# A change to a kernel

A Trainium2 kernel in raw Bass. Each change is traced through the code before it is run; then its result is given, and at the end why.

## The inputs

From the reference program:

~~~python
D_MODEL = 1024
BATCH = 1
SEQ = 1024
DEPTH = 2
CHUNK = 64
CONV_WIDTH = 512
CONV_GROUPS = 8
CONV_K = 3
RWKV_WIDTH = 512
RWKV_HEAD = 64
RWKV_HEADS = RWKV_WIDTH // RWKV_HEAD
D_DECAY_LORA = 64
D_AAA_LORA = 64
D_GATE_LORA = 128
A_COLS = 3 * CONV_WIDTH
RWKV_COLS = 3 * RWKV_WIDTH + D_DECAY_LORA + D_AAA_LORA + D_GATE_LORA
EVEN_IN_COLS = A_COLS + RWKV_COLS
EVEN_MIX_WIDTH = CONV_WIDTH + RWKV_WIDTH
N_HEADS = 16
N_KV_HEADS = 2
GROUP = N_HEADS // N_KV_HEADS
HEAD_DIM = 64
WINDOW = 128
WINDOW_CHUNKS = WINDOW // CHUNK
BAND = WINDOW_CHUNKS * CHUNK
QKV_COLS = (N_HEADS + 2 * N_KV_HEADS) * HEAD_DIM
D_FF = 4 * D_MODEL
EPS = 1e-6
LNX_EPS = 64e-5
NEG_INF = -1e30
N_EVEN = (DEPTH + 1) // 2
N_ODD = DEPTH // 2
kernel_name = "hybrid_conv_rwkv7_swa_sink_encoder"
_drawn_inputs = setup_inputs
def setup_inputs(seed: int = 0) -> dict:
    key = jax.random.key(seed)
    ks = jax.random.split(key, 32)
    nrm = lambda k, shape, scale: jax.random.normal(k, shape, jnp.float32) * scale
    d = D_MODEL
    return {
        "x": nrm(ks[0], (BATCH, SEQ, d), 1.0),
        "norm_mix": 1.0 + nrm(ks[1], (DEPTH, d), 0.02),
        "norm_mlp": 1.0 + nrm(ks[2], (DEPTH, d), 0.02),
        "mlp_up": nrm(ks[3], (DEPTH, d, D_FF), d ** -0.5),
        "mlp_down": nrm(ks[4], (DEPTH, D_FF, d), D_FF ** -0.5),
        "w_in_ab": nrm(ks[5], (N_EVEN, d, EVEN_IN_COLS), d ** -0.5),
        "conv_w": nrm(ks[6], (N_EVEN, CONV_K, CONV_WIDTH), CONV_K ** -0.5),
        "shift_mu": jax.random.uniform(ks[7], (N_EVEN, RWKV_COLS), jnp.float32),
        "w0": jax.random.uniform(ks[8], (N_EVEN, RWKV_WIDTH), jnp.float32, -3.0, 1.0),
        "w_decay2": nrm(ks[9], (N_EVEN, D_DECAY_LORA, RWKV_WIDTH), 0.5 * D_DECAY_LORA ** -0.5),
        "a0": nrm(ks[10], (N_EVEN, RWKV_WIDTH), 0.1),
        "w_aaa2": nrm(ks[11], (N_EVEN, D_AAA_LORA, RWKV_WIDTH), 0.5 * D_AAA_LORA ** -0.5),
        "w_gate2": nrm(ks[12], (N_EVEN, D_GATE_LORA, RWKV_WIDTH), D_GATE_LORA ** -0.5),
        "k_k": 0.85 + nrm(ks[13], (N_EVEN, RWKV_WIDTH), 0.05),
        "k_a": 1.0 + nrm(ks[14], (N_EVEN, RWKV_WIDTH), 0.05),
        "r_k": nrm(ks[15], (N_EVEN, RWKV_HEADS, RWKV_HEAD), 0.1),
        "lnx_w": 1.0 + nrm(ks[16], (N_EVEN, RWKV_WIDTH), 0.02),
        "lnx_b": nrm(ks[17], (N_EVEN, RWKV_WIDTH), 0.02),
        "w_out_ab": nrm(ks[18], (N_EVEN, EVEN_MIX_WIDTH, d), EVEN_MIX_WIDTH ** -0.5),
        "w_qkv": nrm(ks[19], (N_ODD, d, QKV_COLS), d ** -0.5),
        "q_gain": 1.0 + nrm(ks[20], (N_ODD, HEAD_DIM), 0.02),
        "k_gain": 1.0 + nrm(ks[21], (N_ODD, HEAD_DIM), 0.02),
        "sinks": nrm(ks[22], (N_ODD, N_HEADS), 0.5),
        "w_o": nrm(ks[23], (N_ODD, N_HEADS * HEAD_DIM, d), (N_HEADS * HEAD_DIM) ** -0.5),
    }
def setup_inputs(seed=0):
    import zlib
    import numpy as np
    out = dict(_drawn_inputs(seed))
    spreads = {}
    factors = {'w_decay2': 3.162,
     'a0': 3.376,
     'k_k': 8.0,
     'k_a': 3.184,
     'lnx_w': 8.0,
     'lnx_b': 8.0,
     'q_gain': 8.0,
     'k_gain': 8.0,
     'sinks': 4.662}
    for name, (base, spread) in spreads.items():
        noise = np.random.default_rng([zlib.crc32(name.encode()), seed]).standard_normal(out[name].shape)
        drawn = base * np.exp(spread * noise) if base else spread * noise
        out[name] = __import__('jax').numpy.asarray(drawn.astype(out[name].dtype))
    for name, factor in factors.items():
        out[name] = (out[name] * factor).astype(out[name].dtype)
    return out
~~~

## The kernel

This version passes the check below. Parts that the changes do not touch are left out, as marked.

~~~python
from contextlib import ExitStack
import numpy as np
import concourse.bass as bass
from concourse import mybir
from concourse.alu_op_type import AluOpType as ALU
ACT = mybir.ActivationFunctionType
AXX = mybir.AxisListType.X
F32 = mybir.dt.float32
F32R = mybir.dt.float32r
P = 128
D = 1024
S = 1024
KD = D // P
HALF = 512
NT = S // P
RH = 64
# ... lines 17 to 23 left out
WIN = 192
# ... lines 25 to 33 left out
STAGE = {"in": (0, 0), "out": (26, 26), "mlp0": (34, 34), "qkv": (98, 130), "wo": (108, 140),
# ... lines 35 to 38 left out
H_FILL = {"in": 0, "out": 1, "mlp0": 2, "qkv": 3, "wo": 4, "mlp1": 5}
def shape_constants():
# ... lines 41 to 61 left out
    first = seen & (key >= RH)
    c[:, C_DIST + WIN:C_END] = np.where(first, dist, np.float32(1e34))
    return c
def hybrid_trunk(nc, x, norm_mix, norm_mlp, mlp_up, mlp_down, w_in_ab, conv_w, shift_mu, w0,
                 w_decay2, a0, w_aaa2, w_gate2, k_k, k_a, r_k, lnx_w, lnx_b, w_out_ab, w_qkv,
                 q_gain, k_gain, sinks, w_o, consts, out):
    ya_dram = nc.dram_tensor("ya_spill", (4, P, S), F32).ap()
    base = 16512
    def at(name, shape, kb, dt=F32):
        return nc.alloc_sbuf_tensor_at(name, [P] + shape, dt, offset=base + int(kb * 1024))
    X = at("residual", [KD, S], 0)
    Hh = at("h_hi", [KD, S], 32, F32R)
    Hl = at("h_lo", [KD, S], 64, F32R)
    WR = at("w_raw", [2, 1024], 96)
    WH = at("w_hi", [2, 1024], 104, F32R)
    WL = at("w_lo", [2, 1024], 112, F32R)
    ACh = at("mlp_hi", [GF, S], 120, F32R)
    ACl = at("mlp_lo", [GF, S], 136, F32R)
    RKV = at("rkv", [12, S], 120)
# ... lines 81 to 109 left out
    XLC = at("diag_x", [MASKED, 8, 32], 176)
    NTRK = at("nt_rk", [8, 2, P], 80)
    TIT = at("tri_inv_t", [8, P], 88)
    ZZ = at("z_part", [4 * P], 92)
# ... lines 114 to 120 stand in the diff
    Q = at("q_then_o", [KD, S], 120)
    K2 = at("k_zero_padded", [NKV, 2, S + RH], 152)
    VP = at("v_padded", [S + 2 * RH], 169.5)
    QR = at("head_roots", [2 * NT], 188.75)
# ... lines 125 to 132 left out
    with ExitStack() as ctx:
        PS = ctx.enter_context(nc.psum_tensor("ps", [P, 8, HALF], F32))
# ... lines 135 to 137 left out
        w_hi, w_lo = sem("w_hi_done"), sem("w_lo_done")
        acc_done = sem("acc_done")
        acc_free = [sem("acc_free0"), sem("acc_free1")]
        h_hi, h_lo = sem("h_hi_done"), sem("h_lo_done")
# ... lines 142 to 158 left out
        def acc(a_slot, half=None):
            return (PS[:, 2 * a_slot:2 * a_slot + 2, :] if half is None
                    else PS[:, 2 * a_slot + half, :])
        def acc2(a_slot):
            return acc(a_slot).rearrange("p b n -> p (b n)")
# ... lines 164 to 169 left out
        def load_unit(sp, slot, u, src, k=8):
            sp.wait_ge(w_lo, u + 1)
            sp.dma_start(WR[:, slot].rearrange("p (k n) -> p k n", k=k), src).then_inc(w_load[slot], 16)
        def split_hi(act, slot, n, need):
            act.wait_ge(w_load[slot], 16 * n + 16)
            act.wait_ge(acc_done, need)
            nc.scalar.copy(WH[:, slot], WR[:, slot]).then_inc(w_hi, 1)
        def split_lo(dve, slot, u):
            dve.wait_ge(w_hi, u + 1)
            nc.vector.tensor_tensor(WL[:, slot], WR[:, slot], WH[:, slot].bitcast(F32),
                                    ALU.subtract).then_inc(w_lo, 1)
        def load_stage(sp, name, src, units):
            u0, _ = STAGE[name]
            with sp.Fori(0, units // 2) as i:
                for j in range(2):
                    load_unit(sp, j, u0 + 2 * i + j, src[:, :, bass.ds((2 * i + j) * P, P)])
        def load_mlp(sp, l):
            u0, _ = STAGE[f"mlp{l}"]
            with sp.Fori(0, NG) as g:
                for j in range(4):
                    load_unit(sp, j % 2, u0 + 8 * g + j, wup[l][:, :, bass.ds(g * 512 + j * P, P)])
                for d in range(4):
                    src = wdn[l][bass.ds(g, 1)].rearrange("a p k n -> p (a k) n")
                    load_unit(sp, d % 2, u0 + 8 * g + 4 + d, src[:, :, 256 * d:256 * d + 256], k=4)
        def product(t, slot, a_slot, a_half, u, nk, step, off, xh, xl, ready=None, new_unit=True, between=None):
            if new_unit:
                t.wait_ge(w_lo, u + 3)
            t.wait_ge(acc_free[a_slot], a_half + 1)
            for k in range(nk):
                if between and k in between:
                    between[k]()
                if ready is not None:
                    t.wait_ge(ready[0], ready[1] + k + 1)
                w_h = WH[:, slot, k * step + off:k * step + off + P]
                w_l = WL[:, slot, k * step + off:k * step + off + P]
                for ww, xx in ((w_h, xh), (w_h, xl), (w_l, xh)):
                    first, last = k == 0 and ww is w_h and xx is xh, k == nk - 1 and ww is w_l
                    for half in range(2):
                        m = nc.tensor.matmul(acc(a_slot, half), ww,
                                             xx[:, k, half * HALF:(half + 1) * HALF],
                                             start=first, stop=last)
            m.then_inc(acc_done, 1)
        def dense_pe(t, name, units):
            u0, a0_ = STAGE[name]
            fill = H_FILL[name]
            with t.Fori(0, units // 2) as i:
                for j in range(2):
                    product(t, j, j, a0_ // 2 + i, u0 + 2 * i + j, 8, P, 0, Hh, Hl,
# ... lines 218 to 223 stand in the diff
            for tile in range(NT):
                m = nc.tensor.transpose(bank(4 + 2 * (k % 2) + tile // 4)[:, tile % 4],
                                        X[:, k, tile * P:tile * P + P], ident)
            m.then_inc(out_tr, 1)
        acc_banks67 = PS[:, 6:8, :].rearrange("p b n -> p (b n)")
        def mlp_pe(t, l):
            u0, a0_ = STAGE[f"mlp{l}"]
            def first_pair(g, after):
                t.wait_ge(w_lo, u0 + 8 * g + 4 + 3)
                t.wait_ge(acc_free[0], a0_ // 2 + 6 * g + 3)
                for n, (m, k) in enumerate(((0, 0), (0, 1), (0, 2), (1, 0), (1, 1), (0, 3), (1, 2), (1, 3))):
                    if n < 3 or k == 3:
                        t.wait_ge(act_lo, 4 * NG * l + 4 * g + 2 + k)
                    if n == 3:
                        t.wait_ge(acc_free[1], a0_ // 2 + 6 * g + 3)
                    if after and (m, k) == (1, 3):
                        after(t, 0)
                    w_h = WH[:, 0, k * 256 + P * m:k * 256 + P * m + P]
                    w_l = WL[:, 0, k * 256 + P * m:k * 256 + P * m + P]
                    for ww, xx in ((w_h, ACh), (w_h, ACl), (w_l, ACh)):
                        first, last = k == 0 and ww is w_h and xx is ACh, k == 3 and ww is w_l
                        for half in range(2):
                            i = nc.tensor.matmul(acc(m, half), ww, xx[:, k, half * HALF:(half + 1) * HALF],
                                                 start=first, stop=last)
                    if k == 3:
                        i.then_inc(acc_done, 1)
            def group(g, between, after=None):
                for j in range(4):
                    product(t, j % 2, j % 2, a0_ // 2 + 6 * g + j // 2, u0 + 8 * g + j, 8, P, 0,
                            Hh, Hl, ready=(h_lo, 8 * H_FILL[f"mlp{l}"]) if j == 0 else None,
                            between=between if j == 0 else None)
                first_pair(g, after)
                for m in range(2, 8):
                    product(t, m // 2 % 2, m % 2, a0_ // 2 + 6 * g + 2 + m // 2, u0 + 8 * g + 4 + m // 2,
# ... lines 258 to 260 left out
            with t.Fori(1, NG - l) as g:
# ... lines 262 to 270 left out
        def chunk_done(engine, name, k):
            a_next = STAGE[name][1] if name in STAGE else A_END
            engine.wait_ge(acc_free[k % 2], (a_next - 8 + k) // 2 + 2)
        def residual_done(engine, name):
            chunk_done(engine, name, KD - 1)
        def norm_pool(pool, name):
            base = 13 * (NORMS[name] - 1)
            TT = nc.gpsimd.tensor_tensor
            for k in range(KD - 1):
# ... lines 280 to 282 left out
                TT((ST1 if k else ST2)[:, 0:S], X[:, k], X[:, k], ALU.mult).then_inc(sq_pool, 1)
                if k:
                    pool.wait_ge(sq_pool, base + 2 * k)
                    TT(ST2[:, 0:S], ST2[:, 0:S], ST1[:, 0:S], ALU.add).then_inc(sq_pool, 1)
        def norm_act(act, name, row):
            n, f = NORMS[name], H_FILL[name]
            act.wait_ge(acc_done, STAGE[name][1] + 2)
            for k in range(KD):
                chunk_done(act, name, k)
                nc.scalar.activation(Hh[:, k], X[:, k], ACT.Copy, scale=VT[:, row + k:row + k + 1]).then_inc(h_hi, 1)
                if k == 0:
                    chunk_done(act, name, KD - 1)
                    nc.scalar.activation(ST0[:, 0:S], X[:, KD - 1], ACT.Square).then_inc(sq_last, 1)
# ... lines 296 to 307 left out
        def norm_dve(dve, name, row):
            n, f = NORMS[name], H_FILL[name]
            for k in range(KD):
                dve.wait_ge(h_hi, 8 * f + k + 1)
                nc.vector.scalar_tensor_tensor(Hl[:, k], X[:, k], VT[:, row + k:row + k + 1],
                                               Hh[:, k].bitcast(F32), ALU.mult, ALU.subtract).then_inc(h_lo, 1)
                if k == 0:
                    dve.wait_ge(sq_last, n)
                    dve.wait_ge(sq_pool, 13 * n)
                    nc.vector.tensor_tensor(ST2[:, 0:S], ST2[:, 0:S], ST0[:, 0:S], ALU.add).then_inc(ss_add, 1)
# ... lines 318 to 337 left out
        def scale_out(dve, dst, slot):
            nc.vector.tensor_tensor(dst, acc2(slot), RI[:, :], ALU.mult).then_inc(acc_free[slot], 1)
        def h_lo_split(dve, f, k, src, pos=None):
            pos = k if pos is None else pos
            dve.wait_ge(h_hi, 8 * f + pos + 1)
            nc.vector.tensor_tensor(Hl[:, k], src, Hh[:, k].bitcast(F32), ALU.subtract).then_inc(h_lo, 1)
        relu_sq, act_hi = sem("relu_squared"), sem("mlp_hi_done")
        def mlp_act(act, l, g, last=False):
            u0, a0_ = STAGE[f"mlp{l}"]
            ag, n = a0_ + 12 * g, 4 * NG * l + 4 * g
            need = [None, ag + 2, ag + 3, ag + 4, ag + 5, ag + 6, ag + 8, ag + 10, ag + 13]
            for j in range(8):
                if not (last and j == 7):
                    split_hi(act, (j + 1) % 2, u0 // 2 + 4 * g + (j + 1) // 2, need[j + 1])
                if j < 4:
                    act.wait_ge(acc_free[j % 2], a0_ // 2 + 6 * g + j // 2 + 2)
# ... lines 354 to 356 left out
                if last and j == 5:
# ... lines 358 to 365 left out
        def mlp_dve(dve, l, g, last=False):
            u0, a0_ = STAGE[f"mlp{l}"]
            ag, n = a0_ + 12 * g, 4 * NG * l + 4 * g
            for j in range(8):
                if not (last and j == 7):
                    split_lo(dve, (j + 1) % 2, u0 + 8 * g + j + 1)
                if j < 4:
                    dve.wait_ge(acc_done, ag + j + 3)
                    nc.vector.scalar_tensor_tensor(ST0[:, 0:S], acc2(j % 2), 0.0, RI[:, :], ALU.max, ALU.mult)\
                        .then_inc(acc_free[j % 2], 1)
                    dve.wait_ge(act_hi, n + j + 1)
                    nc.vector.tensor_tensor(ACl[:, j], ST1[:, 0:S], ACh[:, j].bitcast(F32),
                                            ALU.subtract).then_inc(act_lo, 1)
                else:
                    for m in (2 * (j - 4), 2 * (j - 4) + 1):
# ... lines 381 to 386 stand in the diff
                for j in range(2):
                    split_hi(act, 1 - j, u0 // 2 + i + j, a0_ + 2 * i + j + 2)
        def residual_dve(dve, name, units):
            u0, a0_ = STAGE[name]
            with dve.Fori(0, units // 2) as i:
                for j in range(2):
                    split_lo(dve, 1 - j, u0 + 2 * i + j + 1)
                    dve.wait_ge(acc_done, a0_ + 2 * i + j + 3)
                    xk = X[:, bass.ds(2 * i + j, 1), :]
                    nc.vector.tensor_tensor(xk, xk, acc2(j).unsqueeze(1), ALU.add).then_inc(acc_free[j], 1)
# ... lines 397 to 400 left out
        def in_act(act):
            def splits(first, end):
                with act.Fori(first, end) as i:
                    for j in range(2):
                        split_hi(act, 1 - j, i + j, 2 * i + j + 2)
# ... lines 406 to 410 left out
            split_hi(act, 1, 12, 26)
        def in_dve(dve):
            dve.wait_ge(h_lo, NT)
# ... lines 414 to 416 left out
            with dve.Fori(0, 2) as i:
                for q in range(2):
                    for r in range(3):
                        j = 3 * q + r
                        split_lo(dve, (j + 1) % 2, 6 * i + j + 1)
                        dve.wait_ge(acc_done, 6 * i + j + 3)
# ... lines 423 to 427 left out
                    dve.wait_ge(acc_free[q], 3 * i + q + 3)
# ... lines 429 to 433 left out
                    for n in (1, 0):
                        dve.wait_ge(conv_step, 4 * g + 3 - n)
                        nc.vector.scalar_tensor_tensor(GL[:, :], cu[:, n:S + n], w[n], GL[:, :], ALU.mult,
                                                       ALU.add).then_inc(conv_step, 1)
# ... lines 438 to 443 left out
            split_lo(dve, 1, 13)
            dve.wait_ge(gl_free, 5)
            shift(dve, 0, 12, 0, 6, WA[:, :].unsqueeze(1))
            split_lo(dve, 0, 14)
            shift(dve, 1, 13, 1, 6, GL[:, :].unsqueeze(1))
            def rkv_shift(i, j):
                shift(dve, 2 * i + (2 + j), 2 * i + j, j, i + 7, RKV[:, bass.ds(2 * i + j, 1), :])
            with dve.Fori(0, 5) as i:
                for j in range(2):
                    split_lo(dve, 1 - j, 2 * i + (15 + j))
                    rkv_shift(i, j)
            split_lo(dve, 1, 25)
            for j in range(2):
                rkv_shift(5, j)
        def shift(dve, n, m, slot, half, dst):
            st = (ST0, ST1)[slot]
            dve.wait_ge(acc_done, 2 * half + (slot + 3))
            dve.wait_ge(shift_done, n + 1)
            scale_out(dve, st[:, 1:S + 1], slot)
            dve.wait_ge(acc_free[slot], half + 2)
# ... lines 464 to 467 left out
            nc.vector.scalar_tensor_tensor(dst, dst, mu, st[:, 1:S + 1].unsqueeze(1), ALU.mult, ALU.add)\
# ... lines 469 to 476 left out
            def wait(self, engine, chunk, step):
                engine.wait_ge(self.sem, len(self.steps) * chunk + (self.steps.index(step) + 1))
# ... lines 479 to 488 left out
        inv_pe = Track("inverse_pe", ["p1_0", "p1_1", "p2_0", "p2_1", "tok1", "tok3", "y4", "tok2", "dtt4", "dt4", "z",
                                      "y5", "dtt5"])
        inv_act = Track("inverse_act", ["tok1", "tok3", "half", "y4", "full", "tok2", "z", "y5"])
# ... lines 492 to 504 left out
        TOK_SLOT = {"tok1": (0, B_M[0]), "tok2": (1, B_M[0]), "tok3": (2, B_M[1])}
        def at_start(tile, n):
            return isinstance(tile, int) and tile < n
        def part(c, first):
            return RKV[:, first:first + 4, c * P:c * P + P]
# ... lines 510 to 523 left out
        def body_pe(t, n):
# ... lines 525 to 546 left out
            def row_products(q, b):
# ... lines 548 to 553 left out
                inv_pe.done(m, f"p{q + 1}_{b}")
            def to_tokens(name):
                for p in range(4):
                    src = {"tok1": ARBK[:, s, B_, p], "tok2": ARBK[:, s, K_, p],
                           "tok3": RKV[:, 8 + p, n * P:n * P + P]}[name]
                    m = TR(bank(TOK_SLOT[name][1])[:, p], src, ident)
                inv_pe.done(m, name)
# ... lines 561 to 591 left out
            if state:
                if c:
                    out_dve.wait(t, c - 1, "yb")
                for h in range(8):
                    lo = RH * (h % 2)
                    MM(PS[lo:lo + RH, B_OUT, P * (h // 2):P * (h // 2) + P], TOK[:, 2, RH * h:RH * h + RH],
                       NTRK[:, h, 1], start=(h < 2), stop=False, skip_group_check=True)
                for p in range(4):
# ... lines 600 to 605 stand in the diff
                            m = MM(PS[half_rows(h % 2), B_M[0], RH * (h // 2):RH * (h // 2) + RH],
                                   left[:, RH * h:RH * h + RH], right[:, RH * h:RH * h + RH],
                                   start=right is not UU and h < 2, stop=right is UU,
                                   skip_group_check=True)
                    sums_pe.done(m, "s")
                for h in range(8):
                    lo = RH * (h % 2)
                    m = MM(PS[lo:lo + RH, B_OUT, P * (h // 2):P * (h // 2) + P], UU[:, RH * h:RH * h + RH],
                           MTRB[:, h, 1], start=False, stop=True, skip_group_check=True)
# ... lines 615 to 623 left out
                    m = MM(PS[:, B_PREP, 2 * p:2 * p + 2], T6[:, p], blk[:, 0:P:RH], start=True, stop=True)
                prep_pe.done(m, "n2")
            if inv:
                level_y(0)
# ... lines 628 to 636 stand in the diff
                level_y(1)
            if state:
                out_act.wait(t, c, "sq")
                out_dve.wait(t, c, "d")
# ... lines 641 to 646 stand in the diff
                row_products(1, 1)
                level_y(2)
            if prep:
                prep_act.wait(t, e, "spread")
# ... lines 651 to 653 left out
            if inv:
# ... lines 655 to 658 left out
                to_tokens("tok3")
                level_dt(3)
            if state:
                out_act.wait(t, c, "spread")
# ... lines 663 to 668 stand in the diff
                    prep_dve.wait(t, e, "zas")
                for b in two:
                    q0, q1 = quarter(2 * b), quarter(2 * b + 1)
                    for h in range(8):
                        m = MM(block_bank(B_H, 32)[q1, h], MTRB[q0, h, 0, q1], TIC[q0, h], start=True, stop=True)
                inv_pe.done(m, "y4")
# ... lines 675 to 678 left out
                for p in range(4):
                    MM(bank(B_Z)[:, p], ARBK[:, s, A_, p], SP_[:, p], start=(p == 0), stop=False, skip_group_check=True)
# ... lines 681 to 688 left out
                inv_pe.done(m, "dtt4")
# ... lines 690 to 692 left out
                inv_pe.done(m, "dt4")
# ... lines 694 to 697 left out
            if inv:
                inv_act.wait(t, n, "tok3")
                for h in range(8):
# ... lines 701 to 706 stand in the diff
                    m = MM(block_bank(B_H, RH)[low, h], MTRB[top, h, 0, low], TI5[top, h], start=True, stop=True)
                inv_pe.done(m, "y5")
            if state:
                out_dve.wait(t, c, "m1")
                for p in range(4):
# ... lines 712 to 717 stand in the diff
                    m = MM(block_bank(B_H, RH)[top, h], Y5[low, h], TIT[low, h, low], start=True, stop=True)
                inv_pe.done(m, "dtt5")
        def body_act(act, n):
# ... lines 721 to 726 left out
            def tokens(name):
                slot, bank_n = TOK_SLOT[name]
                inv_pe.wait(act, n, name)
# ... lines 730 to 745 left out
                prep_pe.wait(act, e, "n2")
                prep_act.done(A(NR[:, :], PS[:, B_PREP, 0:2 * NP_], ACT.Sqrt), "nrm")
            if state:
# ... lines 749 to 756 stand in the diff
                prep_dve.wait(act, e, "rcp")
                dst, src = by_head(T6[:, :], NR[:, :])
                prep_act.done(nc.scalar.copy(dst, src), "spread")
            if inv:
                level_y(2)
# ... lines 762 to 769 stand in the diff
            if state:
# ... lines 771 to 778 stand in the diff
                nc.scalar.copy(TI5[quarter(0), :, 0:32], TIC[quarter(0)])
                inv_act.done(nc.scalar.copy(TI5[quarter(1), :, 32:RH], TIC[quarter(1)]), "half")
                inv_pe.wait(act, n, "y4")
# ... lines 782 to 788 left out
            if inv:
                lev_dve.wait(act, n, "tt3")
                if state:
                    st_pe.wait(act, c, "u")
                for q in range(4):
# ... lines 794 to 799 stand in the diff
            if inv:
                inv_pe.wait(act, n, "z")
# ... lines 802 to 807 stand in the diff
            V, L, W = prep_dve, lev_dve, inv_dve
            TT, STT = nc.vector.tensor_tensor, nc.vector.scalar_tensor_tensor
            q0, q1, q2, q3 = (quarter(i) for i in range(4))
            def masked_products(q, b, step):
                inv_pe.wait(dve, n, f"p{q + 1}_{b}")
# ... lines 813 to 816 left out
            def level_sum(k):
                lev_pe.wait(dve, n, f"dt{k}")
                L.wait(dve, n, f"tt{k - 1}" if k else "ti")
                L.done(TT(TIC[:, :], TIC[:, :], block_bank(B_T, 32)[:, 0:8], ALU.add), f"i{k}")
# ... lines 821 to 831 left out
            if inv:
# ... lines 833 to 839 left out
                L.done(TT(TTC[:, :], TTC[:, :], diag_const(C_I32), ALU.add), "tt")
# ... lines 841 to 843 left out
            if prep:
                prep_pe.wait(dve, e, "zw")
                V.done(TT(T0[:, :], bank(B_PREP), vb(V_W0), ALU.add), "zws")
                prep_pe.wait(dve, e, "za")
                V.done(TT(T1[:, :], bank(B_H), vb(V_A0), ALU.add), "zas")
# ... lines 849 to 851 left out
            if state and c < NT - 1:
                state_step(ALU.add, lambda par: PS[half_rows(par), B_M[0], 0:4 * RH].rearrange("p (a m) -> p a m", m=RH),
# ... lines 854 to 859 left out
            if prep:
                flat = lambda ap: ap.rearrange("p a n -> p (a n)")
                prep_act.wait(dve, e, "sw")
                V.done(nc.vector.tensor_tensor_scan(flat(T2[:, :]), CON[:, C_RST:C_RST + 4 * P], flat(T0[:, :]),
                                                    0.0, ALU.mult, ALU.add), "scan")
# ... lines 865 to 869 left out
            if inv:
                level_sum(0)
            if state:
# ... lines 873 to 880 stand in the diff
            if inv:
                level_transpose(0)
            if prep:
# ... lines 884 to 896 left out
                masked_products(1, 1, "n1")
                level_sum(2)
            if state:
# ... lines 900 to 906 stand in the diff
            if prep:
                V.wait(dve, e, "d")
                V.done(TT(T4[:, :], T3[:, :], T0[:, :], ALU.subtract), "dx")
            if inv:
                level_sum(3)
            if prep:
                prep_act.wait(dve, e, "a")
                V.wait(dve, e, "dx")
                V.done(STT(T0[:, :], T1[:, :], -1.0, vb(V_KA), ALU.add, ALU.mult), "ka")
                V.wait(dve, e, "ka")
                V.done(STT(T0[:, :], T0[:, :], 1.0, part(e, 4), ALU.add, ALU.mult), "k2")
# ... lines 918 to 924 left out
                out_dve.done(TT(part(c, 4), part(c, 4), bank(B_OUT), ALU.mult), "m1")
            if inv:
                inv_pe.wait(dve, n, "dt4")
# ... lines 928 to 933 stand in the diff
                V.done(STT(ARBK[:, e % 2, A_], T5[:, :], -1.0, T4[:, :], ALU.mult, ALU.mult), "a_dec")
                prep_act.wait(dve, e, "e2")
                V.done(TT(ARBK[:, e % 2, K_], T0[:, :], T3[:, :], ALU.mult), "k_dec")
# ... lines 937 to 941 left out
            if state:
                out_pool.wait(dve, c, "m2")
                prep_pool.wait(dve, c, "lb")
                out_dve.done(TT(part(c, 4), part(c, 4), BON[:, c % 2], ALU.add), "m4")
            if prep:
                prep_pe.wait(dve, e, "bon")
                if state:
                    out_dve.wait(dve, c, "m4")
                V.done(TT(BON[:, e % 2], bank(B_PREP), part(e, 8), ALU.mult), "bon")
# ... lines 951 to 956 stand in the diff
            if state:
                out_pe.wait(dve, c, "gate")
                out_dve.wait(dve, c, "m4")
                out_dve.done(TT(part(c, 0), part(c, 4), bank(B_OUT), ALU.mult), "yb")
        def body_pool(pool, n):
# ... lines 962 to 964 left out
            if inv:
                prep_dve.wait(pool, n, "bon")
                prep_pool.done(TT(BON[:, n % 2], BON[:, n % 2], vb(V_LB), ALU.add), "lb")
# ... lines 968 to 978 left out
                out_pool.done(TT(part(c, 4), part(c, 4), vb(V_LW), ALU.mult), "m2")
        ya_back = sem("ya_back")
        def mixed_source(k):
# ... lines 982 to 988 stand in the diff
            if k == 0:
                split_hi(act, 0, 13, 28)
        def mixed_dve(dve, k):
            h_lo_split(dve, 1, k, mixed_source(k))
            if k == 0:
                split_lo(dve, 0, 26)
# ... lines 995 to 1000 left out
        def qkv_pe(t):
            u0, a0_ = STAGE["qkv"]
            def unit(j, slot, half, between, ready=None):
                product(t, slot, slot, a0_ // 2 + half, u0 + j, 8, P, 0, Hh, Hl, ready=ready, between=between)
# ... lines 1005 to 1019 left out
            def v_transposes():
                t.wait_ge(acc_free[1], a0_ // 2 + 2)
# ... lines 1022 to 1026 left out
            unit(0, 0, 0, norm_between(t, "qkv"), ready=(h_lo, 8 * H_FILL["qkv"]))
# ... lines 1028 to 1031 left out
            with t.Fori(0, 3) as i:
# ... lines 1033 to 1036 left out
        def qkv_act(act):
            u0, a0_ = STAGE["qkv"]
# ... lines 1039 to 1047 left out
            def step(j, slot, i, n):
                split_hi(act, slot, u0 // 2 + i + 1, a0_ + j + 3)
                if n is not None:
                    act.wait_ge(acc_free[slot], a0_ // 2 + i + 2)
                    inverse_root(n, slot)
            split_hi(act, 1, u0 // 2, a0_ + 2)
# ... lines 1054 to 1056 left out
            with act.Fori(0, 3) as i:
                step(2 * i + 3, 1, i + 1, 2 * i + 2)
                step(2 * i + 4, 0, i + 2, 2 * i + 3)
            act.wait_ge(acc_free[1], a0_ // 2 + 6)
            inverse_root(8, 1)
        def qkv_dve(dve):
            u0, a0_ = STAGE["qkv"]
            def stage(j, slot, n, dst):
                dve.wait_ge(acc_done, a0_ + j + 3)
                if n is not None:
# ... lines 1067 to 1078 left out
            split_lo(dve, 1, u0 + 1)
            stage(0, 0, 0, STB[0])
            split_lo(dve, 0, u0 + 2)
# ... lines 1082 to 1089 left out
            split_lo(dve, 1, u0 + 3)
# ... lines 1091 to 1095 left out
            split_lo(dve, 0, u0 + 4)
            norm(1, 0, Q[:, 0])
            with dve.Fori(0, 3) as i:
                stage(2 * i + 3, 1, 2 * i + 2, STB[1])
                split_lo(dve, 1, u0 + 2 * i + 5)
                norm(2 * i + 2, 1, q(2 * i + 1))
                stage(2 * i + 4, 0, 2 * i + 3, STB[0])
                split_lo(dve, 0, u0 + 2 * i + 6)
# ... lines 1104 to 1169 left out
        def round_pe(t, new, old, s):
            for g in range(4):
                if new is not None and g < 3:
                    score_products(t, new, s, g + 1)
                if g == 3 and new is not None and not (isinstance(new, int) and new == NT - 1):
                    score_products(t, new + 1, 1 - s, 0)
                if old is not None:
                    probs_transposes(t, old, 1 - s, g)
            if old is not None:
                value_products(t, old, 1 - s)
        def round_dve(dve, new, old, s):
            o = 1 - s
            first = C_DIST + WIN if at_start(new, 1) else C_DIST
            dist = CON[:, first:first + WIN]
            for g in range(4):
                hs = slice(4 * g, 4 * g + 4)
                if new is not None:
# ... lines 1187 to 1189 left out
                    for j in range(4):
                        h = 4 * g + j
                        m = nc.vector.scalar_tensor_tensor(
                            PP[:, s, h], dist, -slopes[h],
                            score_banks(g)[:, j // 2, WIN * (j % 2):WIN * (j % 2) + WIN], ALU.mult, ALU.add)
# ... lines 1195 to 1200 left out
                if old is not None:
                    if g == 0:
                        sc_act.wait(dve, old, "sink")
                        pv_dve.done(nc.vector.tensor_tensor(STA[:, o, 4], STA[:, o, 4], STA[:, o, 5], ALU.add), "den")
# ... lines 1205 to 1213 left out
            if new is not None:
                sc_dve.wait(dve, new, "neg3")
                sc_dve.done(nc.vector.tensor_tensor(STA[:, s, 3], SNK[:, :], STA[:, s, 2], ALU.add), "sink")
            if old is not None:
# ... lines 1218 to 1223 left out
        def round_act(act, new, old, s):
            for g in range(4):
                if new is not None:
# ... lines 1227 to 1234 left out
                if old is not None:
                    pv_pe.wait(act, old, f"ta{g}")
                    pv_act.done(nc.scalar.copy(PTA[:, 4 * g:4 * g + 4], bank(4)), f"e{g}")
            if old is not None:
# ... lines 1239 to 1242 left out
        def round_pool(pool, new, old, s):
            o = 1 - s
            if new is not None and not (isinstance(new, int) and new == NT - 1):
                q_tile(pool, new + 1, o)
            if old is not None:
# ... lines 1248 to 1253 left out
            if new is not None:
                v_tile(pool, new, s)
        def attention(engine, one_round):
            one_round(engine, 0, None, 0)
            one_round(engine, 1, 0, 1)
            with engine.Fori(0, (NT - 4) // 2) as i:
# ... lines 1260 to 1264 left out
        def attn_split(eng, act):
            for k in range(KD):
                if act:
                    if k == 0:
                        pv_act.wait(eng, NT - 1, "o1")
                    nc.scalar.copy(Hh[:, k], Q[:, k]).then_inc(h_hi, 1)
# ... lines 1271 to 1288 left out
        def _(sp):
            sp.dma_start(CON[:, 0:C_MU], consts[:, 0:C_MU]).then_inc(ident_in, 16)
            for row, src in PARAMETER_ROWS[0:7]:
                sp.dma_start(VROW[row:row + src.shape[0], :], src).then_inc(const_in, 16)
            with sp.Fori(0, 2) as i:
                for q in range(2):
                    for r in range(3):
                        load_unit(sp, (3 * q + r) % 2, 6 * i + 3 * q + r,
                                  win[:, :, bass.ds(i * 256 + (512 * r + P * q), P)])
            sp.dma_start(CON[:, C_MU:C_DIST], consts[:, C_MU:C_DIST]).then_inc(late_in, 16)
            sp.wait_ge(lora_zero, 1)
            sp.dma_start(LOR[0:RH, 0], w_decay2[0]).then_inc(late_in, 16)
            sp.dma_start(LOR[RH:P, 1], w_aaa2[0]).then_inc(late_in, 16)
            sp.dma_start(LOR[:, 2], w_gate2[0]).then_inc(late_in, 16)
            sp.dma_start(SNK[:, :], sinks.to_broadcast([P, NQ])).then_inc(late_in, 16)
            for j in two:
                load_unit(sp, j, 12 + j, win[:, :, 3072 + P * j:3072 + P * j + P])
# ... lines 1306 to 1312 stand in the diff
            sp.wait_ge(w_lo, STAGE["mlp0"][0] + 1)
            sp.dma_start(CON[:, C_DIST:], consts[:, C_DIST:]).then_inc(dist_in, 16)
            for j in two:
                load_unit(sp, j, u0 + j, wqkv[:, :, S + P * j:S + P * j + P])
            with sp.Fori(0, 4) as i:
                for j in two:
                    load_unit(sp, j, u0 + 2 + 2 * i + j, wqkv[:, :, bass.ds((2 * i + j) * P, P)])
            load_stage(sp, "wo", wo, 8)
            load_mlp(sp, 1)
            oo = out[0].rearrange("(t p) (k n) -> k p t n", p=P, n=P)
            for j in two:
                sp.sem_inc(out_dma[j], 16)
            with sp.Fori(0, KD // 2) as i:
                for j in two:
                    sp.wait_ge(out_st, 2 * i + (j + 3))
                    sp.dma_start(oo[bass.ds(2 * i + j, 1)].rearrange("a p t n -> p (a t) n"), OT[:, j])\
                        .then_inc(out_dma[j], 16)
            for j in two:
                sp.wait_ge(out_dma[j], 16 * (KD // 2 + 1))
        @block.gpsimd
        def _(pool):
# ... lines 1334 to 1343 left out
            for g in range(4):
                pool.wait_ge(conv_done, g + 2)
                pool.dma_start(ya_dram[g], GL[:, :]).then_inc(ya_out, 16)
# ... lines 1347 to 1351 left out
            nc.gpsimd.memset(SP_[:, :], 0.0).then_inc(state_zero, 1)
            nc.gpsimd.memset(TIT[:, :, :], 0.0).then_inc(blocks_zero, 1)
            nc.gpsimd.memset(TI5[0:RH], 0.0).then_inc(blocks_zero, 1)
# ... lines 1355 to 1362 stand in the diff
            nc.gpsimd.memset(K2[:, :, :, :], 0.0).then_inc(pads_zero, 1)
            nc.gpsimd.memset(VP[:, 0:RH], 0.0).then_inc(pads_zero, 1)
            nc.gpsimd.memset(VP[:, RH + S:], 0.0).then_inc(pads_zero, 1)
# ... lines 1366 to 1377 left out
        def x_high(act, tile):
            act.wait_ge(x_gain, tile + 1)
            nc.scalar.copy(Hh[:, :, tile * P:tile * P + P], GX[tile % 2]).then_inc(h_hi, 1)
        @block.scalar
        def _(act):
            for row, src in PARAMETER_ROWS[7:]:
                act.dma_start(VROW[row:row + src.shape[0], :], src).then_inc(const_in, 16)
            for half in two:
                act.dma_start(VROW[V_QG:V_QG + 1, RH * half:RH * half + RH], q_gain).then_inc(const_in, 16)
                act.dma_start(VROW[V_KG:V_KG + 1, RH * half:RH * half + RH], k_gain).then_inc(const_in, 16)
            for tile in range(NT):
                cols = slice(tile * P, tile * P + P)
                act.wait_ge(x_tr, tile + 3)
                nc.scalar.copy(X[:, :, cols], x_banks(tile)).then_inc(x_ev, 1)
# ... lines 1392 to 1399 left out
                if tile == NT - 3:
                    split_hi(act, 0, 0, 1)
# ... lines 1402 to 1404 left out
            rms_spread(act, 0)
            in_act(act)
            for n in range(-1, NT + 1):
# ... lines 1408 to 1414 stand in the diff
            norm_act(act, "qkv", V_MIX + KD)
            qkv_act(act)
            attention(act, round_act)
            attn_split(act, True)
            residual_act(act, "wo", 8)
            norm_act(act, "mlp1", V_MLP + KD)
            with act.Fori(0, NG - 1) as g:
                mlp_act(act, 1, g)
            mlp_act(act, 1, NG - 1, last=True)
# ... lines 1424 to 1426 left out
        def _(t):
            t.sem_inc(acc_done, 2)
# ... lines 1429 to 1440 left out
            t.wait_ge(h_lo, NT)
            product(t, 0, 0, 0, 0, 8, P, 0, Hh, Hl, between=norm_between(t, "in"))
            product(t, 1, 1, 0, 1, 8, P, 0, Hh, Hl)
            with t.Fori(1, 13) as i:
                for j in two:
                    product(t, j, j, i, 2 * i + j, 8, P, 0, Hh, Hl)
# ... lines 1447 to 1453 stand in the diff
            score_products(t, 0, 0, 0)
            attention(t, round_pe)
            dense_pe(t, "wo", 8)
            mlp_pe(t, 1)
        @block.vector
        def _(dve):
            dve.sem_inc(w_lo, 2)
            for j in two:
                dve.sem_inc(acc_free[j], 1)
# ... lines 1463 to 1474 left out
            for tile in range(NT + 1):
                if tile < NT:
                    dve.wait_ge(x_ev, tile + 3)
                    if tile >= 2:
                        dve.wait_ge(h_lo, tile - 1)
                    nc.vector.tensor_tensor(GX[tile % 2], X[:, :, tile * P:tile * P + P], vb(V_MIX, KD),
                                            ALU.mult).then_inc(x_gain, 1)
                if tile == NT - 1:
                    split_lo(dve, 0, 0)
                if tile:
                    dve.wait_ge(h_hi, tile)
                    cols = slice((tile - 1) * P, tile * P)
                    nc.vector.tensor_tensor(Hl[:, :, cols], GX[(tile - 1) % 2], Hh[:, :, cols].bitcast(F32),
                                            ALU.subtract).then_inc(h_lo, 1)
            rms_invert(dve, 0)
            in_dve(dve)
            dve.wait_ge(late_in, 16 * N_LATE)
            for n in range(-1, NT + 1):
# ... lines 1493 to 1499 stand in the diff
            norm_dve(dve, "qkv", V_MIX + KD)
            qkv_dve(dve)
            nc.vector.tensor_scalar(NSNK[:, :], SNK[:, :], -1.0, None, ALU.mult).then_inc(nsnk_ok, 1)
# ... lines 1503 to 1506 left out
            residual_dve(dve, "wo", 8)
            norm_dve(dve, "mlp1", V_MLP + KD)
            with dve.Fori(0, NG - 1) as g:
                mlp_dve(dve, 1, g)
            mlp_dve(dve, 1, NG - 1, last=True)
# ... lines 1512 to 1527 left out
~~~

## The check

Each version is built for the chip and then run in the instruction-level simulator with its race detector on. The run must end, and the outputs must be finite and agree with the reference within bounds. A version can fail by a data race, a semaphore race, a deadlock, NaN or inf, wrong values, a read of memory that it has not written, or a refusal by the build. The simulator fills memory that was never written with NaN and refuses most reads of bytes that still belong to an earlier tile. The race detector takes semaphore waits and drains, with what follows from them, as order. Queue order serves between TensorE's matmuls and transposes, except in the row-tile case below; on another engine it does not order a compute instruction's write after an earlier compute instruction's read, whatever the distance. It also counts as data races, when nothing orders them, two engines on one PSUM bank and 32-partition quadrant, reads included; two matmuls from different row tiles of one tiling mode into one bank and quadrant; and two Pool instructions in which different Q7 cores both read or both write the same 16 partitions, the cores being counted from each operand's start partition. A wait on an engine's compute instruction covers its earlier compute instructions. Most reads of SBUF or PSUM bytes last written under another tensor's name are refused, padding included.

## Change 1, to the kernel above

~~~diff
--- before.py
+++ after.py
@@ -114,7 +114,7 @@
     UU = at("u_part", [4 * P], 94)
     Y5 = at("half_y", [8, RH], 108)
     TI5 = at("half_inv", [8, RH], 110)
-    SQO = at("head_squares", [4, P], 116)
+    SQO = at("head_squares", [4, P], 184)
     BON = at("bonus", [2, 4, P], 180)
     SP_ = at("state_in", [4, P], 186)
     GG = at("decay_to_next", [4], 188)
@@ -218,6 +218,28 @@
                             ready=(h_lo, 8 * fill) if j == 0 else None)
         act_lo = sem("mlp_lo_done")
         out_tr, out_st, out_dma = sem("out_transposed"), sem("out_staged"), [sem("out_dma0"), sem("out_dma1")]
+        def out_part(t, j, ks):
+            u0, a0_ = STAGE["out"]
+            if ks[0] == 0:
+                t.wait_ge(w_lo, u0 + j + 3)
+                t.wait_ge(acc_free[j], a0_ // 2 + 1)
+            for k in ks:
+                t.wait_ge(h_lo, 8 * H_FILL["out"] + k + 1)
+                w_h, w_l = WH[:, j, k * P:k * P + P], WL[:, j, k * P:k * P + P]
+                for ww, xx in ((w_h, Hh), (w_h, Hl), (w_l, Hh)):
+                    first, last = k == 0 and ww is w_h and xx is Hh, k == 7 and ww is w_l
+                    for half in range(2):
+                        m = nc.tensor.matmul(acc(j, half), ww, xx[:, k, half * HALF:(half + 1) * HALF],
+                                             start=first, stop=last, skip_group_check=True)
+            if ks[-1] == 7:
+                m.then_inc(acc_done, 1)
+        def out_pe_rest(t):
+            u0, a0_ = STAGE["out"]
+            for j in range(2):
+                out_part(t, j, (4, 5, 6, 7))
+            with t.Fori(1, 4) as i:
+                for j in range(2):
+                    product(t, j, j, a0_ // 2 + i, u0 + 2 * i + j, 8, P, 0, Hh, Hl)
         def out_transposes(t, k):
             chunk_done(t, "end", k)
             t.wait_ge(out_st, k + 1)
@@ -381,6 +403,18 @@
                         dve.wait_ge(acc_done, ag + 4 + m + 3)
                         nc.vector.tensor_tensor(X[:, m], X[:, m], acc2(m % 2), ALU.add)\
                             .then_inc(acc_free[m % 2], 1)
+        def out_residual_act(act):
+            u0, a0_ = STAGE["out"]
+            for n in range(1, 8):
+                split_hi(act, (n + 1) % 2, (u0 + n + 1) // 2, a0_ + n + 2)
+        def out_residual_dve(dve):
+            u0, a0_ = STAGE["out"]
+            for n in range(8):
+                if n:
+                    split_lo(dve, (n + 1) % 2, u0 + n + 1)
+                dve.wait_ge(acc_done, a0_ + n + 3)
+                nc.vector.tensor_tensor(X[:, n], X[:, n], acc2(n % 2), ALU.add)\
+                    .then_inc(acc_free[n % 2], 1)
         def residual_act(act, name, units):
             u0, a0_ = STAGE[name]
             with act.Fori(0, units // 2) as i:
@@ -600,6 +634,8 @@
                     MM(bank(B_OUT)[:, p], SP_[:, p], ARBK[:, c % 2, R_, p], start=False, stop=False,
                        skip_group_check=True)
                 st_dve.wait(t, c, "u")
+                if n == NT:
+                    out_part(t, 1, (0,))
                 if c < NT - 1:
                     for left, right in ((TOK[:, 1], TOK[:, 2]), (TOK[:, 0], UU)):
                         for h in range(8):
@@ -628,9 +664,13 @@
                 inv_dve.wait(t, n, "m0")
                 row_products(0, 1)
                 level_dt(0)
+            if n == NT:
+                out_part(t, 1, (1,))
             if state:
                 st_act.wait(t, c, "o")
                 out_pe.done(MM(bank(B_OUT), blk, part(c, 4), start=True, stop=True), "mean")
+            if n == NT:
+                out_part(t, 0, (2,))
             if inv:
                 inv_dve.wait(t, n, "m1")
                 row_products(1, 0)
@@ -641,6 +681,8 @@
                 for p in range(NP_):
                     m = MM(PS[:, B_OUT, 2 * p:2 * p + 2], SQO[:, p], blk[:, 0:P:RH], start=True, stop=True)
                 out_pe.done(m, "var")
+            if n == NT:
+                out_part(t, 0, (3,))
             if inv:
                 level_dt(1)
                 inv_dve.wait(t, n, "n0")
@@ -663,6 +705,8 @@
                 for p in range(NP_):
                     m = TR(bank(B_OUT)[:, p], SQO[:, p], ident)
                 out_pe.done(m, "vt")
+            if n == NT:
+                out_part(t, 1, (2, 3))
             if inv:
                 lev_dve.wait(t, n, "i3")
                 if prep:
@@ -701,6 +745,8 @@
                     m = MM(PS[:, B_Z, RH * h:RH * h + RH], NTRK[:, h, 0], TOK[:, 2, RH * h:RH * h + RH],
                            start=False, stop=True, skip_group_check=True)
                 inv_pe.done(m, "z")
+                if n == NT - 1:
+                    out_part(t, 0, (0,))
                 inv_act.wait(t, n, "half")
                 inv_dve.wait(t, n, "tt4_1")
                 for h in range(8):
@@ -712,6 +758,8 @@
                     m = MM(bank(B_OUT)[:, p], LOR[:, 2, p * P:(p + 1) * P], GL[:, c * P:c * P + P],
                            start=True, stop=True)
                 out_pe.done(m, "gate")
+            if n == NT - 1:
+                out_part(t, 0, (1,))
             if inv:
                 inv_act.wait(t, n, "y5")
                 for h in range(8):
@@ -749,8 +797,8 @@
                 out_dve.wait(act, c, "d")
                 out_act.done(A(SQO[:, :], part(c, 4), ACT.Square), "sq")
             if n == NT:
-                mixed_act(act, 0)
-                mixed_act(act, 1)
+                mixed_act(act, 2)
+                mixed_act(act, 3)
             if inv:
                 level_y(1)
             if prep:
@@ -762,8 +810,6 @@
             if state:
                 out_pe.wait(act, c, "var")
                 out_act.done(A(VR[:, :], PS[:, B_OUT, 0:2 * NP_], ACT.Sqrt, bias=VT[:, 91:92], scale=1.0 / RH), "sd")
-            if n == NT:
-                mixed_act(act, 2)
             if inv:
                 tokens("tok1")
                 level_y(3)
@@ -771,8 +817,6 @@
                 out_dve.wait(act, c, "rcp")
                 dst, src = by_head(SQO[:, :], VR[:, :])
                 out_act.done(nc.scalar.copy(dst, src), "spread")
-            if n == NT:
-                mixed_act(act, 3)
             if inv:
                 tokens("tok3")
                 lev_dve.wait(act, n, "i3")
@@ -794,6 +838,9 @@
                     m = nc.scalar.copy(TIT[quarter(q), :, quarter(q)], TTC[quarter(q)])
                 inv_act.done(m, "full")
                 tokens("tok2")
+                if n == NT - 1:
+                    mixed_act(act, 0)
+                    mixed_act(act, 1)
             if prep:
                 prep_dve.wait(act, e, "end")
                 prep_act.done(A(GS[:, e % 2], GSR[:, :], ACT.Exp, scale=-KAPPA), "g")
@@ -802,6 +849,9 @@
                 inv_act.done(nc.scalar.copy(ZZ[:, :], PS[:, B_Z]), "z")
                 inv_pe.wait(act, n, "y5")
                 inv_act.done(nc.scalar.copy(Y5[RH:P], block_bank(B_H, RH)[RH:P]), "y5")
+                if n == NT - 1:
+                    inv_pe.wait(act, n, "dtt5")
+                    split_hi(act, 1, 13, 28)
         def body_dve(dve, n):
             inv, state, prep = 0 <= n < NT, n > 0, n + 1 < NT
             c, e = n - 1, n + 1
@@ -873,8 +923,7 @@
                 out_pe.wait(dve, c, "mean")
                 out_dve.done(STT(part(c, 4), bank(B_OUT), -1.0 / RH, part(c, 4), ALU.mult, ALU.add), "d")
             if n == NT:
-                mixed_dve(dve, 0)
-                mixed_dve(dve, 1)
+                mixed_dve(dve, 2)
             if prep:
                 prep_act.wait(dve, e, "nrm")
                 V.done(nc.vector.tensor_scalar(NR[:, :], NR[:, :], 1e-12, None, ALU.max), "max")
@@ -900,7 +949,6 @@
                 out_act.wait(dve, c, "sd")
                 out_dve.done(nc.vector.reciprocal(VR[:, :], VR[:, :]), "rcp")
             if n == NT:
-                mixed_dve(dve, 2)
                 mixed_dve(dve, 3)
             if inv:
                 level_transpose(2)
@@ -928,6 +976,9 @@
                 W.done(nc.vector.tensor_copy(TI5[q1, :, 0:32], block_bank(B_H, 32)[q1, 8:16]), "t4")
                 W.done(nc.vector.tensor_copy(TIT[q0, :, q1], block_bank(B_H, 32)[q0, 8:16]), "tt4_0")
                 W.done(nc.vector.tensor_copy(TIT[q2, :, q3], block_bank(B_H, 32)[q2, 8:16]), "tt4_1")
+                if n == NT - 1:
+                    mixed_dve(dve, 0)
+                    mixed_dve(dve, 1)
             if prep:
                 prep_act.wait(dve, e, "e1x")
                 V.wait(dve, e, "kkn")
@@ -951,6 +1002,8 @@
             if inv:
                 inv_pe.wait(dve, n, "dtt5")
                 W.done(nc.vector.tensor_copy(TIT[0:RH, :, RH:P], block_bank(B_H, RH)[0:RH]), "tt5")
+                if n == NT - 1:
+                    split_lo(dve, 1, 27)
             if inv and prep:
                 prep_act.wait(dve, e, "g")
                 next_dve.done(TT(GG[:, :], GS[:, n % 2, 1], GS[:, e % 2, 0], ALU.mult), "gg")
@@ -982,7 +1035,7 @@
             return RKV[:, k + 8] if k < 4 else RKV[:, k - 4]
         def mixed_act(act, k):
             if k == 0:
-                act.wait_ge(ya_back, 16)
+                act.wait_ge(ya_back, 32)
             if k == 4:
                 out_dve.wait(act, NT - 1, "yb")
             nc.scalar.copy(Hh[:, k], mixed_source(k)).then_inc(h_hi, 1)
@@ -1306,7 +1359,6 @@
             with sp.Fori(0, 6) as i:
                 for j in two:
                     load_unit(sp, j, 14 + 2 * i + j, win[:, :, bass.ds(i * 256 + (1536 + P * j), P)])
-            inv_pe.wait(sp, NT - 1, "p2_1")
             load_stage(sp, "out", wout, 8)
             load_mlp(sp, 0)
             u0 = STAGE["qkv"][0]
@@ -1355,8 +1407,13 @@
             pool.wait_ge(blocks_zero, 2)
             for n in range(-1, NT):
                 body_pool(pool, n)
+                if n == NT - 2:
+                    inv_pe.wait(pool, n, "tok3")
+                    pool.dma_start(RKV[:, 8:12, 0:S - P], ya_dram.rearrange("g p n -> p g n")[:, :, 0:S - P])\
+                        .then_inc(ya_back, 16)
             inv_pe.wait(pool, NT - 1, "tok3")
-            pool.dma_start(RKV[:, 8:12], ya_dram.rearrange("g p n -> p g n")).then_inc(ya_back, 16)
+            pool.dma_start(RKV[:, 8:12, S - P:], ya_dram.rearrange("g p n -> p g n")[:, :, S - P:])\
+                .then_inc(ya_back, 16)
             body_pool(pool, NT)
             norm_pool(pool, "mlp0")
             residual_done(pool, "mlp0")
@@ -1408,7 +1465,7 @@
                 body_act(act, n)
             for k in range(4, KD):
                 mixed_act(act, k)
-            residual_act(act, "out", 8)
+            out_residual_act(act)
             norm_act(act, "mlp0", V_MLP)
             with act.Fori(0, NG) as g:
                 mlp_act(act, 0, g)
@@ -1447,7 +1504,7 @@
             t.wait_ge(late_in, 16 * N_LATE)
             for n in range(-1, NT + 1):
                 body_pe(t, n)
-            dense_pe(t, "out", 8)
+            out_pe_rest(t)
             mlp_pe(t, 0)
             qkv_pe(t)
             t.wait_ge(k2_in, 32)
@@ -1493,7 +1550,7 @@
                 body_dve(dve, n)
             for k in range(4, KD):
                 mixed_dve(dve, k)
-            residual_dve(dve, "out", 8)
+            out_residual_dve(dve)
             norm_dve(dve, "mlp0", V_MLP)
             with dve.Fori(0, NG) as g:
                 mlp_dve(dve, 0, g)
~~~

### Trace

1. Hunks in order.
   - SQO moves from offset 116 to 184.
   - `out_part` and `out_pe_rest` are new: WH/WL, Hh/Hl, accumulator banks 0-3, `w_lo`, `acc_free`, `h_lo`, `acc_done`.
   - `out_residual_act` and `out_residual_dve` are new, with the splits shifted by one unit.
   - body_pe: slot 0 gets k=0,1 at n=NT-1 and k=2,3 at n=NT. Slot 1 gets k=0, k=1 and k=2,3 at n=NT.
   - body_act: mixed chunks 0,1 move to n=NT-1, chunks 2,3 follow "sq" at NT, and `split_hi(act, 1, 13, 28)` follows dtt5.
   - body_dve: mixed 0,1 follow tt4_1 at NT-1, mixed 2 follows "d", mixed 3 follows "rcp", and `split_lo(dve, 1, 27)` follows tt5.
   - `ya_back` is awaited at 32, and the reload becomes two DMAs.
   - The SP wait on p2_1 goes. Three callers are swapped.

2. SQO space. [4,P] fp32 is 2 KiB, so it covers 184..186. BON is [2,4,P], 4 KiB from 180, and ends at 184. SP_ starts at 186. It fits exactly among the printed tensors. The old place, 116..118, was in WL slot 1 (116..120), which unit 27 now fills early, so the move is needed. SQO's readers at NT (var, vt) are preceded by "sq" and "spread" writes under the same name. Lines 81 to 109 are left out, so another tenant of 184..186 cannot be excluded from print.

3. Does split 27 hit live scratch? WH slot 1 is 108..112, holding Y5 (108..110) and TI5 (110..112). TI5 is read by PE in "y5", and Y5 by PE in "dtt5". ACT runs `inv_pe.wait(act, n, "dtt5")` before the copy, and DVE's TI5 write "t4" precedes the PE read of it. That wait closes reads and writes. WL slot 1 has no printed tenant any more.

4. Split 26 is in `mixed_act(0)`/`mixed_dve(0)`, now at NT-1. It writes WH slot 0 (104..108) and WL slot 0 (112..116). Chunks 0,1 write Hh 32..40 and Hl 64..72. Printed scratch in Hl starts at NTRK 80, with TIT 88, ZZ 92 and UU 94, none of which is touched. The places of TOK, MTRB, ARBK, TIC and T0 to T6 are left out. MTRB and TOK are still read at NT, so a tenant there would matter. The printed lines show no overlap.

5. The removed SP wait. Load 26 waits `w_lo` 27 and load 27 waits 28. The count is 2 plus units 0..25, which is 28, so both loads start when the in stage ends. Reuse of WR is covered: slot 0's last reader, unit 24, is counted at 27, and unit 25 at 28. Could 96..104 hold loop scratch? The printed scratch at 108, 110 and 116 avoids WR and the slot-0 halves. The rest is left out.

6. Reload of RKV[8:12]. The first DMA writes columns 0..S-P, chunks 0..NT-2. Chunk NT-2 is read by tok3, which is awaited. It is also read by "bon" of e=NT-2, covered by `prep_dve.wait(pool, n, "bon")` in body_pool(NT-2). Prep at n=NT-2 reads chunk NT-1, columns the DMA leaves alone. The second DMA waits tok3 of NT-1, and body_pool(NT-1) waits bon of NT-1. Can partial counts satisfy 32? Two DMAs give at most 32 together, so 32 means both landed. The spill's `ya_out` wait is left out in both versions.

7. Counts. `h_lo` is 8 after the in stage, and `out_part` k waits 8+k+1, which is 9..12 for chunks 0..3, in the order DVE produces them. Slot 0 waits `w_lo` 29 (unit 26) and slot 1 waits 30 (unit 27). `acc_free` is awaited at 14, that is 1 plus 13 in-stage frees. Unit 26's k=7 increments `acc_done` to 29, then unit 27's to 30, in that order by `out_pe_rest`.

8. Splits afterwards. ACT n=1 is slot 0, load 14 (unit 28), need 29. Unit 26's product gives that. n=2 is slot 1, (29)//2=14, unit 29, need 30. n=7 is slot 0, 34//2=17, unit 34, need 35, reached after unit 32. DVE at n=0 skips the split because 27 is done, and at n=1 it waits `w_hi` 29. Product i=1 waits `w_lo` 31 and `acc_free[0]` 15, the first residual add. The last trip, unit 33, waits `w_lo` 36 after split 33 at n=6. These agree with the mlp0 stage, which starts at 34.

9. Deadlock at NT-1? PE has issued tok3, y4, dtt4, dt4 and z before it blocks on `w_lo` 29. ACT's mixed_act(0) needs `ya_back` 32. Pool needs tok3 and its own m2, which comes from DVE m1. DVE's m1 precedes mixed_dve, and its vt is issued by PE before y4. DVE needs dt4, already issued. Then ACT takes z and, once PE passes `out_part(t, 0, (0,))`, y5. `out_part(t, 0, (1,))` waits `h_lo` 10, which needs nothing of y5. PE then issues dtt5, ACT splits 27, and DVE, past m4 and tt5, splits low. No cycle is visible. Lines 968 to 978 of body_pool are left out.

10. Deadlock at NT? `out_part(t, 1, (0,))` and `(1,)` need only work from NT-1. "mean" is issued before `out_part(t, 0, (2,))`. DVE d, ACT sq, mixed_act 2,3 and mixed_dve 2 then release it. "var" comes before `out_part(t, 0, (3,))`, so sd, rcp and mixed_dve 3 can run. `out_part(t, 1, (2, 3))` follows vt and needs nothing new. No cycle here either.

11. PSUM. Slot 0 is banks 0,1, opened after z at NT-1. It stays open while y5 and dtt5 go to B_H and gate, mean, var and vt to B_OUT. Slot 1, banks 2,3, opens after `st_dve.wait(t, c, "u")`, whose DVE instruction follows tt5, the last B_H read. The state-sum products on B_M[0] stop at c<NT-1. Their DVE read at NT-1 and ACT's tok2 evacuation both precede the h_lo increment that PE awaits. The bank numbers and the bank of the u product are left out. A start there in banks 0,1 would clear the bits the Trainium skill's PSUM page describes for an open group. Nothing printed puts it there.

12. Operands. `out_part` starts each bank once, at k==0 with w_h and Hh, and sums the rest in order, with the same shapes and F32R types as `product`. The group flag changes only the group check. Hh 4..7 are still gated by yb in mixed_act(4).

13. Weighing. Semaphore counts, unit numbering, DMA columns and printed scratch all close. The riskiest new access is split 27 over Y5/TI5, closed by the wait on "dtt5". After it come the early writes to Hh/Hl chunks 0,1 and the WR load without its guard, where the layout is unseen. The forecast is a pass, with a data race from a hidden overlay as the main alternative.

Verdict before the run: it passes the check (chance of passing: 71 in 100).

### Result

The version passed the check.

## Why change 1 passed

A near version failed with a data race:

~~~text
PsumBankConflict: PSUM bank conflict (core 0): PE WRITE(ps) and the earlier DVE READ(ps) both use PSUM bank 3, partitions 0-31, and nothing orders them: the earlier instruction is DVE instruction #524 and engine PE is only synchronized with DVE instructions through #523.
Prior Instruction I-11343 : DVE TensorCopy wait:S[state_pe]>=15 out=[dt.float32@u_part_96_set:[[512, 128], [1, 512]]] in=[dt.float32@ps_set+1536:[[4096, 128], [1, 512]]]  update:S[state_dve]++1
[cut]
~~~

From that version to this one:

~~~diff
--- before.py
+++ after.py
@@ -634,7 +634,7 @@
                     MM(bank(B_OUT)[:, p], SP_[:, p], ARBK[:, c % 2, R_, p], start=False, stop=False,
                        skip_group_check=True)
+                st_dve.wait(t, c, "u")
                 if n == NT:
                     out_part(t, 1, (0,))
-                st_dve.wait(t, c, "u")
                 if c < NT - 1:
                     for left, right in ((TOK[:, 1], TOK[:, 2]), (TOK[:, 0], UU)):
~~~

Slot 1 of the new product is the tightest place. `out_part(t, 1, (0,))` starts matmuls into `PS[:, 2:4]`, banks 2 and 3, while the last state step still uses one of them. The message shows that use. A DVE TensorCopy reads `ps_set+1536`, and 1536 / 512 = bank 3, into `u_part`, then increments `state_dve`.

This version keeps `st_dve.wait(t, c, "u")` before `if n == NT: out_part(t, 1, (0,))`. PE therefore starts only after that copy, and every DVE instruction before it, has finished. The near version puts the wait after `out_part`. Its message says PE was synchronized only through DVE #523, while the bank 3 read is #524, the instruction the moved wait would have covered. The waits inside `out_part` (`w_lo`, `acc_free`, `h_lo`) do not cover it. PE's own queue order does not order another engine's read.

The rule is that two engines on one PSUM bank and 32-partition quadrant need an order. The message states it, and the Trainium skill's PSUM page says the chip raises `PSUM_COLLISION` and may return wrong data. A chip run of either version was not run.

The trace in hindsight. The forecast was right. Step 11 decided it by naming `st_dve.wait(t, c, "u")` before slot 1 opens, but it tied the wait to "the last B_H read". It left the bank of the u product open. The message puts the u copy in bank 3, so the wait guards that copy directly.

Step 5 is false in "both loads start when the in stage ends": load 26 waits for `w_lo` 27, met before unit 25 is split; only load 27 needs 28. Step 13 ranks Y5/TI5 first; the near fault was in PSUM.

Steps 2, 4, 5, 9 and 11 rested partly on left-out lines. The pass settles, for the simulator, the doubts on hidden SBUF tenants, the unguarded WR load, body_pool and banks 0 and 1.

To carry over. When matmuls for a later stage are moved into a loop's last trip, list each engine still reading the target PSUM banks and check that the wait on its last read stands before the first new matmul.
